# A change to a kernel

A Trainium2 kernel in raw Bass. Each change is traced through the code before it is run; then its result is given, and at the end why.

## The inputs

From the reference program:

~~~python
D_MODEL = 1024
BATCH = 1
SEQ = 256
DEPTH = 1
DA_HEADS = 4
DA_HEAD_DIM = 64
DA_WIDTH = DA_HEADS * 2 * DA_HEAD_DIM
SB_HEADS = 8
SB_HEAD_DIM = 64
SB_WIDTH = SB_HEADS * SB_HEAD_DIM
ROPE_THETA = 10000.0
Q_BLOCK = 128
IN_SIZES = (DA_WIDTH, DA_WIDTH, DA_WIDTH, SB_WIDTH, SB_WIDTH, SB_WIDTH, D_MODEL, D_MODEL)
IN_WIDTH = 3 * DA_WIDTH + 3 * SB_WIDTH + 2 * D_MODEL
N_EXPERTS = 32
TOP_K = 4
D_FF = D_MODEL
SWIGLU_LIMIT = 7.0
SWIGLU_ALPHA = 1.702
MOE_BLOCK = 256
NORM_EPS = 1e-5
kernel_name = "hybrid_diffattn_stickbreak_moe"
_drawn_inputs = setup_inputs
def setup_inputs(seed: int = 0) -> dict:
    key = jax.random.key(seed)
    ks = jax.random.split(key, 24)
    f32 = jnp.float32
    L, D, E, F = DEPTH, D_MODEL, N_EXPERTS, D_FF
    def nrm(k, shape, scale):
        return jax.random.normal(k, shape, f32) * scale
    return {
        "x": nrm(ks[0], (BATCH, SEQ, D), 1.0),
        "norm_mix_g": 1.0 + nrm(ks[1], (L, D), 0.01),
        "w_in": nrm(ks[2], (L, D, IN_WIDTH), D ** -0.5),
        "lambda_q1": nrm(ks[3], (L, DA_HEAD_DIM), 0.1),
        "lambda_k1": nrm(ks[4], (L, DA_HEAD_DIM), 0.1),
        "lambda_q2": nrm(ks[5], (L, DA_HEAD_DIM), 0.1),
        "lambda_k2": nrm(ks[6], (L, DA_HEAD_DIM), 0.1),
        "da_subln_g": 1.0 + nrm(ks[7], (L, 2 * DA_HEAD_DIM), 0.01),
        "w_da_out": nrm(ks[8], (L, DA_WIDTH, D), DA_WIDTH ** -0.5),
        "w_sb_out": nrm(ks[9], (L, SB_WIDTH, D), SB_WIDTH ** -0.5),
        "w_o": nrm(ks[10], (L, D, D), D ** -0.5),
        "norm_ffn_g": 1.0 + nrm(ks[11], (L, D), 0.01),
        "w_router": nrm(ks[12], (L, D, E), D ** -0.5),
        "b_router": nrm(ks[13], (L, E), 0.01),
        "w_gate": nrm(ks[14], (L, E, D, F), D ** -0.5),
        "b_gate": nrm(ks[15], (L, E, F), 0.01),
        "w_up": nrm(ks[16], (L, E, D, F), D ** -0.5),
        "b_up": nrm(ks[17], (L, E, F), 0.01),
        "w_down": nrm(ks[18], (L, E, F, D), F ** -0.5),
        "b_down": nrm(ks[19], (L, E, D), 0.01),
        "norm_final_g": 1.0 + nrm(ks[20], (D,), 0.01),
    }
def setup_inputs(seed=0):
    import zlib
    import numpy as np
    out = dict(_drawn_inputs(seed))
    spreads = {}
    factors = {'lambda_q2': 25.781,
     'da_subln_g': 3.667,
     'b_gate': 21.592,
     'b_up': 31.649,
     'b_down': 51.857,
     'norm_final_g': 200.0,
     'norm_ffn_g': 3.603,
     'b_router': 2.703}
    for name, (base, spread) in spreads.items():
        noise = np.random.default_rng([zlib.crc32(name.encode()), seed]).standard_normal(out[name].shape)
        drawn = base * np.exp(spread * noise) if base else spread * noise
        out[name] = __import__('jax').numpy.asarray(drawn.astype(out[name].dtype))
    for name, factor in factors.items():
        out[name] = (out[name] * factor).astype(out[name].dtype)
    return out
~~~

## The kernel

This version passes the check below. Parts that the changes do not touch are left out, as marked.

~~~python
from contextlib import ExitStack
import numpy as np
import concourse.bass as bass
import concourse.mybir as mybir
from concourse.alu_op_type import AluOpType as ALU
F32 = mybir.dt.float32
BF16 = mybir.dt.bfloat16
I32 = mybir.dt.int32
ACT = mybir.ActivationFunctionType
AX = mybir.AxisListType
P = 128
T = 256
NT = T // P
D = 1024
KC = D // P
HD = 64
HEADS = 8
DA_HEADS = 4
W512 = 512
# ... lines 20 to 40 left out
LAMBDA_INIT = 0.2
LIMIT = 7.0
ALPHA = 1.702
Q_SCALE = HD ** -0.5
MASKED = -1e30
TAKEN = 3e38
BLOCKS = 3 * P
SEG = BLOCKS + 2
C_ID, C_ROPE, C_IOTA, C_SEED = 0, 128, 640, 704
C_MDA = C_SEED + SEG
C_KEEP = C_MDA + 2 * P
# ... lines 52 to 69 left out
class Steps:
    def __init__(self, engine, semaphore, base=0):
        self.engine, self.semaphore, self.base, self.n = engine, semaphore, base, 0
    def step(self, instruction):
        instruction.then_inc(self.semaphore, 1)
        self.n += 1
    def settle(self):
        self.engine.wait_ge(self.semaphore, self.base + self.n)
QB, KB, VB, QA, KA, VA, GA0, GA1, GB0, GB1 = range(10)
STEP_OF_SLOT = [QB, KB, VB, QA, KA, VA, GA0, GA1, GB0, GB1]
# ... lines 80 to 86 stand in the diff
    return 0, 3 if k % 2 else 1, 2
STEP_COLS = {QA: 0, KA: 512, VA: 1024, QB: 1536, KB: 2048, VB: 2560, GA0: 3072, GA1: 3584, GB0: 4096, GB1: 4608}
# ... lines 89 to 101 left out
def build(nc, x_d, first_d, lam_q1, lam_k1, lam_q2, lam_k2, subln_g, norm_ffn_g, w_router, b_router, b_gate, b_up,
          b_down4, norm_final_g, head_d, experts_d, const_d, out_d):
    ctx = ExitStack()
    with ctx:
        def sb(name, cols, dt=F32):
            return ctx.enter_context(nc.sbuf_tensor(name, [P, cols], dt))
        def sem(name):
            return ctx.enter_context(nc.semaphore(name))
        ring = sb("ring", SLOTS_AT_ALL * SLOT_COLS)
# ... lines 111 to 115 left out
        def slot(s, rows, cols):
            return whole(s).rearrange("p (c n) -> p c n", c=rows)
# ... lines 118 to 125 left out
        lam_in = carve(whole(8), 2048 + C_KEEP - C_SEED, 256)
        rope_t = carve(whole(8), 2304 + C_KEEP - C_SEED, 2 * T)
        r_w = carve(whole(9), 0, 4 * (BLOCKS + SEG))
# ... lines 129 to 142 left out
        g_sub = sb("g_sub", 1)
# ... lines 144 to 156 left out
        roots = carve(r_kv, 3 * W512, T)
        inv_rms = carve(r_wt, 512, T)
        hg = r_w[:, 0:2048].rearrange("p (c t) -> p c t", c=KC)
        hT = r_a1[:, :].rearrange("p (c t) -> p c t", c=KC)
# ... lines 161 to 163 left out
        a_sum1, a_sum2 = (spare[:, 3 * D + k * W512:3 * D + (k + 1) * W512].rearrange("p (c t) -> p c t", c=4)
                          for k in range(2))
        a_sum3, a_sum4 = (r_o[:, k * W512:(k + 1) * W512].rearrange("p (c t) -> p c t", c=4) for k in range(2))
# ... lines 167 to 171 left out
        qbT = r_a2[:, 0:1024].rearrange("p (c t) -> p c t", c=4)
        sga = r_a2[:, :].rearrange("p (c t) -> p c t", c=KC)
        hTr = [r[:, :].rearrange("p (c t) -> p c t", c=KC) for r in (xT_r, g_r)]
        xT = xT_r[:, :].rearrange("p (c s) -> p c s", c=KC)
        kbT = r_kv[:, 0:1024].rearrange("p (c t) -> p c t", c=4)
        vb3 = r_kv[:, 1024:2048].rearrange("p (a n) -> p a n", a=NT)
# ... lines 178 to 184 left out
        qaT = r_qa[:, 1024:2048].rearrange("p (c t) -> p c t", c=4)
        sgb = r_qa[:, :].rearrange("p (c t) -> p c t", c=KC)
        braw = r_ob[:, 0:2 * BQ].rearrange("p (w n) -> p w n", w=2)
        bpart = [r[:, lo:lo + BQ].bitcast(BF16).rearrange("p (w n) -> p w n", w=2)
# ... lines 189 to 200 stand in the diff
        s_sum2 = r_ka[:, :].rearrange("p (c n) -> p c n", c=2)
        o_sum1, o_sum2, o_sum3, o_sum4 = (r_tb[:, k * T:(k + 1) * T].rearrange("p (c t) -> p c t", c=2)
                                          for k in range(4))
        diff_w = slot(HEAD_SLOT[11], 4, D)
# ... lines 205 to 226 left out
        lam4, lamv = small[:, 8:12], small[:, 12:14]
        g_sub8 = small[:, 14:15]
# ... lines 229 to 264 left out
        def bank(b, n=1):
            return ps[:, b * W512:(b + n) * W512]
# ... lines 267 to 274 left out
        ld_first, last_rows = [sem(f"ld_first{c}") for c in range(KC)], sem("last_rows")
# ... lines 276 to 283 left out
        ld_vectors, ld_router = sem("ld_vectors"), sem("ld_router")
        ld_bd4, ld_gfin, ld_bias, ld_bias3 = sem("ld_bd4"), sem("ld_gfin"), sem("ld_bias"), sem("ld_bias3")
# ... lines 286 to 288 left out
        dve_own, act_own = sem("dve_own"), sem("act_own")
        rstd_ready = sem("rstd_ready")
        squared, summed, sum_spread, rooted, hg_ready, h_ready = (sem(n) for n in (
# ... lines 292 to 297 stand in the diff
        gate_ready = sem("gate_ready")
        rope_done = sem("rope_done")
# ... lines 300 to 325 left out
        def rounds_after_first(engine, body, before=None, resume=None, after=None):
# ... lines 327 to 341 left out
        def _(sp_):
# ... lines 343 to 347 left out
            def small_loads():
# ... lines 349 to 351 left out
                sp_.dma_start(r_w[:, 2304:2304 + C_END - C_KEEP], const_d[:, C_KEEP:C_END]).then_inc(ld_const2, 16)
                for w, b in enumerate((b_gate, b_up)):
                    sp_.dma_start(braw[:, w, :], b.rearrange("e (q n) -> (e q) n", n=BQ)).then_inc(ld_bias, 16)
                for k, v in enumerate((lam_q1, lam_k1, lam_q2, lam_k2)):
                    sp_.dma_start(lam_in[:, k * HD:(k + 1) * HD], v[0].partition_broadcast(P)).then_inc(ld_vectors, 16)
                sp_.dma_start(g_ffn[:, :], norm_ffn_g).then_inc(ld_vectors, 16)
                sp_.dma_start(g_sub[:, :], subln_g[0].rearrange("(p c) -> p c", c=1)).then_inc(ld_vectors, 16)
            def later_loads():
                sp_.dma_start(br[:, :], b_router[0].partition_broadcast(P)).then_inc(ld_router, 16)
                sp_.dma_start(wr3, w_router.rearrange("(c p) e -> p c e", c=KC)).then_inc(ld_router, 16)
# ... lines 362 to 450 left out
            sp_.wait_ge(*slot_free[HEAD_SLOT[13]])
# ... lines 452 to 478 left out
        def _(pool):
# ... lines 480 to 486 stand in the diff
            nc.gpsimd.tensor_copy(one_b[:, :], stage[:, C_ONEP - C_KEEP:C_ONEP - C_KEEP + P])
            nc.gpsimd.tensor_copy(e3_b[:, :], stage[:, C_E3 - C_KEEP:C_END - C_KEEP]).then_inc(const_cast, 1)
            own = Steps(pool, bias_parts)
            pool.wait_ge(ld_bias, 16 * 2)
            own.step(nc.gpsimd.tensor_copy(bpart[0], braw))
            for k in (1, 2):
                own.settle()
                own.step(nc.gpsimd.tensor_tensor(braw, braw, bpart[k - 1], ALU.subtract))
# ... lines 495 to 503 left out
        def _(act):
            own = Steps(act, act_own)
            act.dma_start(ident, const_d[:, C_ID:C_ID + P]).then_inc(ld_id, 16)
            def root(a, b):
                return nc.scalar.activation(std[:, a:b], ssq[:, a:b], ACT.Sqrt, scale=1.0 / D, bias=eps)
            act.wait_ge(zeroed, 1)
            nc.scalar.activation(table_junk, ones_row, ACT.Sqrt)
            for b in range(2):
                for c in range(4 * b, 4 * b + 4):
                    act.wait_ge(ld_first[c], 16)
                nc.scalar.activation(squares[:, 4 * b:4 * b + 4, :], x_in[:, 4 * b:4 * b + 4, :],
# ... lines 515 to 522 stand in the diff
                return ps[:, (i % 2) * 2 * W512:((i % 2) * 2 + 2) * W512]
            def seven_first_copy(k):
                act.wait_ge(seven_done, 6 * k + 1)
                nc.scalar.copy(result(SEVEN[k], 1, 0), seven_bank(k, 0)).then_inc(seven_first, 1)
            def seven_copies(k):
                seven_first_copy(k)
                seven_second_copy(k)
            def seven_second_copy(k):
# ... lines 531 to 536 stand in the diff
                z = bank(4, 4).rearrange("p (h n) -> p h n", h=4)
                nc.scalar.activation(left_over[:, :, 1:T + 1], z[:, :, 0:T], ACT.Sigmoid, scale=-1.0)
# ... lines 539 to 545 stand in the diff
                nc.scalar.copy(aT, bank(4, 4).rearrange("p (h n) -> p h n", h=4)[:, :, 0:BLOCKS]).then_inc(sb_aT, 1)
            def stick_out(g):
                act.wait_ge(sb_o, g + 1)
# ... lines 549 to 570 stand in the diff
                    act.wait_ge(da_nm, h + 1)
                    nc.scalar.activation(pb[:, h, 0:T], pb[:, h, 0:T], ACT.Exp, bias=nmx[:, h, 0:1],
                                         accum_out=den[:, h, 0:1])
# ... lines 574 to 580 stand in the diff
                for hd, a in ((hd, a) for hd in heads for a in range(NT)):
                    c0 = (hd % 2) * T + a * P
                    junk = 2 * (hd % 2) + a
                    last = nc.scalar.activation(r_w[:, junk_at + junk * P:junk_at + (junk + 1) * P], bank(6 + hd // 2)[:, c0:c0 + P],
                                                ACT.Square,
                                                accum_out=ossq[:, 2 * hd + a:2 * hd + a + 1])
                last.then_inc(da_ssq, 1)
            act.wait_ge(ld_bias3, 16 * 12)
# ... lines 589 to 610 left out
            nc.scalar.activation(oT[:, 0:2, :], bank(4).rearrange("p (c t) -> p c t", c=2), ACT.Copy,
                                 scale=g_sub8).then_inc(oT_act, 1)
# ... lines 613 to 620 left out
            def router_input(a, b, turn):
                act.wait_ge(tx_done, turn)
                act.wait_ge(ld_router, 16 * 2)
                act.wait_ge(ld_vectors, 16 * 6)
# ... lines 625 to 629 left out
            nc.scalar.activation(sq_junk, x3[:, 0, :], ACT.Square, accum_out=ssq[:, 0:1]).then_inc(ssq2_ready, 1)
# ... lines 631 to 634 left out
            nc.scalar.activation(sq_junk[:, 0:W512], x3[:, 1, W512:D], ACT.Square,
                                 accum_out=ssq_half).then_inc(ssq2_ready, 1)
            router_input(1, 1, 3)
            act.wait_ge(ssq2_ready, 2)
            for k, total in enumerate((ssq_third, ssq[:, 1:2])):
                act.wait_ge(x1, 3 + k)
                act.wait_ge(ssq2_ready, 2 + k)
                nc.scalar.activation(sq_junk[:, 0:T], x3[:, 1, k * T:(k + 1) * T], ACT.Square,
                                     accum_out=total).then_inc(ssq2_ready, 1)
            act.wait_ge(ssq2_ready, 4)
            act.wait_ge(bias_ready, 1)
            nc.scalar.activation(std[:, 1:2], ssq[:, 1:2], ACT.Sqrt, scale=1.0 / D, bias=root_bias).then_inc(std2_ready, 1)
            for a in range(NT):
                act.wait_ge(neg_top, a + 1)
                nc.scalar.activation(ex[:, a, :], lg[:, a, 0:E], ACT.Exp, bias=rt[:, 4 + a:5 + a]).then_inc(ex_ready, 1)
# ... lines 650 to 659 left out
            def expert_iteration(i, it, closing=False):
                for q in range(PAIRS_PER_ITER):
# ... lines 662 to 664 left out
                    nc.scalar.activation(sg_s, g_s, ACT.Sigmoid, scale=ALPHA).then_inc(sig_ready, 1)
# ... lines 666 to 683 left out
            for a in range(NT):
                for half in range(2):
                    act.wait_ge(y_added, 2 * a + half + 1)
                    nc.scalar.activation(fin_junk[:, (2 * a + half) * W512:(2 * a + half + 1) * W512],
                                         x3[:, a, half * W512:(half + 1) * W512], ACT.Square,
                                         accum_out=fin_ssq[:, 2 * a + half:2 * a + half + 1]).then_inc(ssq1_ready, 1)
# ... lines 690 to 694 left out
            for half in range(2):
                cols = slice(half * W512, (half + 1) * W512)
                act.wait_ge(fin_g, half + 1)
                nc.scalar.activation(x3[:, 0, cols], xg[:, cols], ACT.Copy,
                                     scale=rstd[:, 0:1]).then_inc(fin_done0, 1)
        @block.vector
        def _(dve):
            own = Steps(dve, dve_own)
            for c in range(KC):
                dve.wait_ge(ld_first[c], 16)
                nc.vector.tensor_scalar(hg[:, c, :], x_in[:, c, :], g_mix[:, c:c + 1], None,
                                        ALU.mult).then_inc(hg_ready, 1)
            for b in range(2):
                dve.wait_ge(squared, b + 1)
                own.step(nc.vector.tensor_tensor(pair_sums[b].rearrange("p (c t) -> p c t", c=2),
                                                 squares[:, 4 * b:4 * b + 2, :], squares[:, 4 * b + 2:4 * b + 4, :],
                                                 ALU.add))
                own.settle()
# ... lines 713 to 755 stand in the diff
                dve.wait_ge(slot_loaded[HEAD_SLOT[i]], 16 * head_turn(i))
                nc.vector.tensor_tensor(b12, b12, b11, ALU.subtract).then_inc(b_sums, 1)
                if k:
                    dve.wait_ge(seven_done, 6 * k - 4)
                dve.wait_ge(b_sums, 4 * k + 1)
                nc.vector.tensor_tensor(b_sum2, b22, b12, ALU.subtract).then_inc(b_sums, 1)
            def later_sums(k):
                (b11, b12), (b21, b22) = blocks_of(SEVEN[k])
                if k:
                    dve.wait_ge(seven_done, 6 * k)
                dve.wait_ge(b_sums, 4 * k + 2)
                nc.vector.tensor_tensor(b_sum3, b_sum2, b11, ALU.subtract).then_inc(b_sums, 1)
                nc.vector.tensor_tensor(b_sum4, b21, b_sum2, ALU.subtract).then_inc(b_sums, 1)
            def add_second(k):
                i = SEVEN[k]
                dve.wait_ge(seven_first, k + 1)
                dve.wait_ge(seven_done, 6 * k + 2)
                nc.vector.tensor_tensor(result(i, 0, 1), seven_bank(k, 1), result(i, 1, 0), ALU.add).then_inc(seven_read, 1)
            def add_fourth(k):
                i = SEVEN[k]
                dve.wait_ge(seven_done, 6 * k + 4)
                nc.vector.tensor_tensor(result(i, 1, 1), seven_bank(k, 1), result(i, 1, 0), ALU.add).then_inc(seven_read, 1)
            def add_fifth(k):
                i = SEVEN[k]
                dve.wait_ge(seven_done, 6 * k + 5)
                dve.wait_ge(seven_read, 5 * k + 2)
                nc.vector.tensor_tensor(result(i, 1, 1), seven_bank(k, 2), result(i, 1, 1), ALU.add).then_inc(seven_read, 1)
            def add_sixth(k):
                i = SEVEN[k]
                dve.wait_ge(seven_done, 6 * k + 6)
                nc.vector.tensor_tensor(result(i, 1, 0), seven_bank(k, 1), result(i, 1, 0), ALU.add).then_inc(seven_read, 1)
            def add_last(k):
                i = SEVEN[k]
                wait_step(i)
# ... lines 790 to 806 stand in the diff
                if g:
                    dve.wait_ge(sb_o, g)
                own.settle()
                nc.vector.memset(left_over[:, :, 0:1], 0.0)
                nc.vector.memset(left_over[:, :, T + 1:T + 2], 0.0).then_inc(sb_gap, 1)
            def stick_scan(g, heads):
                dve.wait_ge(sb_gap, g + 1)
                dve.wait_ge(sb_f, g + 1)
                for hh in heads:
                    own.step(nc.vector.tensor_tensor_scan(left_over[:, hh, 1:SEG], left_over[:, hh, 1:SEG],
                                                          seed[:, 1:SEG], 0.0, ALU.mult, ALU.add))
            def stick_weights(g):
                own.settle()
                dve.wait_ge(sb_beta, g + 1)
                nc.vector.tensor_tensor(zb[:, :, 0:T], zb[:, :, 0:T], left_over[:, :, 0:T], ALU.mult)
                nc.vector.tensor_tensor(zb[:, :, T:BLOCKS], zb[:, :, T:BLOCKS], left_over[:, :, T + 1:SEG - 1],
                                        ALU.mult).then_inc(sb_a, 1)
            def rotate(i, scale):
                dst = step_out[i]
                dve.wait_ge(seven_left, SEVEN.index(i) + 1)
                dve.wait_ge(seven_read, 5 * SEVEN.index(i) + 5)
                x4 = dst.rearrange("p (g w) t -> p g w t", g=2)
                turned = r_tb.rearrange("p (g w t) -> p g w t", g=2, w=2)
                cos, sin = rope_t[:, 0:T], rope_t[:, T:2 * T]
                own.settle()
                for w in range(2):
                    own.step(nc.vector.scalar_tensor_tensor(out=turned[:, :, w, :], in0=x4[:, :, 1 - w, :],
                                                            scalar=(-scale, scale)[w],
                                                            in1=sin.unsqueeze(1).to_broadcast([P, 2, T]), op0=ALU.mult,
                                                            op1=ALU.mult))
                own.settle()
                own.step(nc.vector.scalar_tensor_tensor(out=dst, in0=dst, scalar=scale,
                                                        in1=cos.unsqueeze(1).to_broadcast([P, 4, T]), op0=ALU.mult,
                                                        op1=ALU.mult))
                own.settle()
# ... lines 842 to 891 stand in the diff
            own.step(nc.vector.tensor_tensor(o_sum3, o11, o21, ALU.subtract))
            own.settle()
            own.step(nc.vector.tensor_tensor(o_sum2, o_sum1, o11, ALU.subtract))
            own.settle()
            nc.vector.tensor_tensor(o_sum4, o12, o_sum2, ALU.subtract).then_inc(half_sums, 1)
            dve.wait_ge(slot_loaded[HEAD_SLOT[10]], 16 * 2)
            nc.vector.tensor_tensor(s12, s12, s11, ALU.subtract).then_inc(half_sums, 1)
            def diff_max(heads):
                for h in heads:
# ... lines 901 to 905 left out
                    nc.vector.tensor_tensor_reduce(
                        out=pb[:, h, T:BLOCKS], in0=s[:, T:BLOCKS], in1=mask_da[:, 0:P], scale=1.0, scalar=-3e38,
                        op0=ALU.add, op1=ALU.max, accum_out=mx[:, h, 1:2]).then_inc(da_read, 1)
# ... lines 909 to 911 left out
            def diff_weights(heads):
                for hd in heads:
# ... lines 914 to 917 left out
                    own.step(nc.vector.tensor_scalar(c2[:, hd, :], rden[:, h2, :], lamv[:, 1:2], None, ALU.mult))
# ... lines 919 to 924 left out
                    for a, (lo, hi) in enumerate(spans):
                        last = nc.vector.scalar_tensor_tensor(out=pb[:, h1, lo:hi], in0=pb[:, h1, lo:hi],
# ... lines 927 to 952 stand in the diff
                dve.wait_ge(slot_loaded[HEAD_SLOT[12 + half]], 16 * 2)
            for k in range(2):
                part = w12[:, 2 * k:2 * k + 2, :]
                nc.vector.tensor_tensor(part, part, w11[:, 2 * k:2 * k + 2, :], ALU.subtract).then_inc(w_sums, 1)
            dve.wait_ge(da_ssq, 2)
            nc.vector.tensor_scalar(ossq, ossq, 1.0 / P, NORM_EPS, ALU.mult, ALU.add).then_inc(da_var, 1)
            dve.wait_ge(da_std, 1)
            own.step(nc.vector.reciprocal(orstd, ossq))
# ... lines 961 to 969 left out
            nc.vector.tensor_tensor(s11, s_sum2, s11, ALU.subtract).then_inc(half_sums, 1)
            dve.wait_ge(yb_done, 2)
            nc.vector.tensor_tensor(s21, s21, s_sum2, ALU.subtract).then_inc(half_sums, 1)
            dve.wait_ge(yb_done, 3)
            dve.wait_ge(half_sums, 6)
            nc.vector.tensor_tensor(d_sum2, d22, d12, ALU.subtract).then_inc(half_sums, 1)
# ... lines 976 to 982 left out
            def mix(tokens, features):
# ... lines 984 to 987 left out
                nc.vector.tensor_tensor(to, to, corner(sgb, tokens, features), ALU.add).then_inc(mix_ready, 1)
# ... lines 989 to 1006 left out
            nc.vector.tensor_tensor(e_sum4, e12, e_sum2, ALU.subtract).then_inc(half_sums, 1)
# ... lines 1008 to 1018 left out
            nc.vector.tensor_tensor(d11, d_sum2, d11, ALU.subtract).then_inc(half_sums, 1)
# ... lines 1020 to 1187 left out
            for a in range(NT):
                dve.wait_ge(ex_ready, a + 1)
                own.step(nc.vector.tensor_tensor_reduce(out=ex[:, a, :], in0=ex[:, a, :], in1=mask[:, a, :], scale=1.0,
                                                        scalar=0.0, op0=ALU.mult, op1=ALU.add,
                                                        accum_out=rt[:, 6 + a:7 + a]))
# ... lines 1193 to 1213 left out
            def expert_iteration(i, it, closing=False):
                steps = Steps(dve, dve_own, it * DVE_STEPS_PER_ITER + base)
                for q in range(PAIRS_PER_ITER):
# ... lines 1217 to 1232 left out
                    for half in range(2):
# ... lines 1234 to 1241 left out
                        nc.vector.scalar_tensor_tensor(out=g_s[:, cols], in0=u_s[:, cols], scalar=1.0, in1=g_s[:, cols],
                                                       op0=ALU.add, op1=ALU.mult).then_inc(act_ready, 1)
# ... lines 1244 to 1250 left out
            def next_round(r):
                nc.vector.tensor_scalar(rkx, rkx, -float(SLOTS), None, ALU.add).then_inc(rank_moved, 1)
# ... lines 1253 to 1256 left out
            def add_experts(a):
                for half in range(2):
                    cols = slice(half * W512, (half + 1) * W512)
                    dve.wait_ge(sc_done, rounds * (SC_PER_PAIR * PAIRS) + 2 * a + half)
                    nc.vector.tensor_tensor(x3[:, a, cols], bank(Y_B + 2 * a + half), x3[:, a, cols],
                                            ALU.add).then_inc(y_added, 1)
            def half_bias(a):
                dve.wait_ge(ssq1_ready, 2 * a + 1)
                nc.vector.tensor_scalar(fin_bias[:, a:a + 1], fin_ssq[:, 2 * a:2 * a + 1], 1.0 / D, NORM_EPS, ALU.mult,
                                        ALU.add).then_inc(fin_bias_ready, 1)
# ... lines 1267 to 1271 left out
            for a in range(NT):
                dve.wait_ge(fin_std, a + 1)
                nc.vector.reciprocal(rstd[:, a:a + 1], std[:, a:a + 1]).then_inc(rstd_ready, 1)
# ... lines 1275 to 1281 left out
        @block.tensor
        def _(pe):
# ... lines 1284 to 1302 stand in the diff
                            last = mm(seven_bank(k, g).rearrange("p f t -> p (f t)"), a[:, c, :], b[:, c, :],
                                      start=start and c == 0, stop=c == 3, skip_group_check=True)
                        return last
                    for f in range(2):
                        for c in range(4):
                            last = mm(seven_bank(k, g)[:, f, :], b[:, c, f * P:(f + 1) * P], a[:, c, :],
                                      start=start and f == 0 and c == 0, stop=c == 3, skip_group_check=True)
# ... lines 1310 to 1319 stand in the diff
                    after_first()
                pe.wait_ge(seven_first, k + 1)
# ... lines 1322 to 1332 stand in the diff
                product(1, a22, b_sum4, False).then_inc(seven_done, 1)
# ... lines 1334 to 1339 stand in the diff
                pe.wait_ge(summed, 1)
                mm(bank(0)[:, 0:T], ones, sums[0], start=True, stop=True).then_inc(sum_spread, 1)
            def project_first():
                for c in range(KC):
                    pe.wait_ge(hg_ready, c + 1)
                    for j in range(4):
                        if (c, j) == (KC - 2, 2):
                            spread_sum()
                        last = mm(bank(4 + j)[:, 0:T], w_first[:, c, j * P:(j + 1) * P], hg[:, c, :], start=c == 0,
                                  stop=c == KC - 1)
                last.then_inc(step_done, 1)
            def stick_scores(g):
                for hh in (0, 2):
# ... lines 1353 to 1355 left out
                    for c, rows, z in pair:
                        mm(z[:, T:BLOCKS], qbT[rows, c, P:T], kbT[rows, c, P:T], start=True, stop=True).then_inc(sb_z, 1)
            def stick_turn(g):
                if g == 0:
                    pe.wait_ge(ld_id, 16)
                pe.wait_ge(sb_a, g + 1)
                for hh in range(4):
                    for k in range(3):
                        last = nc.tensor.transpose(bank(4 + hh)[:, k * P:(k + 1) * P], zb[:, hh, k * P:(k + 1) * P], ident)
# ... lines 1365 to 1372 stand in the diff
                    for j, h, o in pair:
                        mm(o, vb3[:, 1, h * HD:(h + 1) * HD], aT[:, j, P:BLOCKS], start=True, stop=False)
                    for j, h, o in pair:
                        last = mm(o[:, 0:P], vb3[:, 0, h * HD:(h + 1) * HD], aT[:, j, 0:P], start=False, stop=True)
                last.then_inc(sb_o, 1)
            pe.wait_ge(zeroed, 1)
# ... lines 1379 to 1397 stand in the diff
                if g == 0:
                    pe.wait_ge(sb_ev, 2)
                else:
                    pe.wait_ge(da_read, 4)
                heads = [(slice(h * (HD // 2), (h + 1) * (HD // 2)), bank(4 + (4 * g + h + 1) % 4)) for h in range(4)]
                for keys, cols, queries in ((slice(0, T), slice(0, T), slice(0, P)),
                                            (slice(P, T), slice(T, BLOCKS), slice(P, T))):
                    for w in range(2):
                        for rows, s in heads:
                            last = mm(s[:, cols], qaT[rows, 2 * g + w, queries], kaT[rows, 2 * g + w, keys],
# ... lines 1408 to 1414 stand in the diff
                    pe.wait_ge(da_wt, hd - 1)
                else:
# ... lines 1417 to 1421 left out
            def first_weights():
                transpose_weights(0)
                transpose_weights(1)
            def head_values(hd):
                pe.wait_ge(da_wt, hd + 1)
                o = bank(6 + hd // 2)[:, (hd % 2) * T:(hd % 2 + 1) * T]
                w = wT[:, hd % 2, :]
                v = va3[:, :, hd * P:(hd + 1) * P]
# ... lines 1430 to 1438 stand in the diff
            transpose_weights(3)
# ... lines 1440 to 1447 stand in the diff
                    for a in range(NT):
                        c0 = (hd % 2) * T + a * P
# ... lines 1450 to 1767 left out
    for n, step in enumerate(STEP_OF_SLOT):
        c0 = STEP_COLS[step]
        if step in (QA, KA):
# ... lines 1771 to 1818 left out
~~~

## The check

Each version is built for the chip and then run in the instruction-level simulator with its race detector on. The run must end, and the outputs must be finite and agree with the reference within bounds. A version can fail by a data race, a semaphore race, a deadlock, NaN or inf, wrong values, a read of memory that it has not written, or a refusal by the build. The simulator fills memory that was never written with NaN and refuses most reads of bytes that still belong to an earlier tile. The race detector takes semaphore waits and drains, with what follows from them, as order. Queue order serves between TensorE's matmuls and transposes, except in the row-tile case below; on another engine it does not order a compute instruction's write after an earlier compute instruction's read, whatever the distance. It also counts as data races, when nothing orders them, two engines on one PSUM bank and 32-partition quadrant, reads included; two matmuls from different row tiles of one tiling mode into one bank and quadrant; and two Pool instructions in which different Q7 cores both read or both write the same 16 partitions, the cores being counted from each operand's start partition. A wait on an engine's compute instruction covers its earlier compute instructions. Most reads of SBUF or PSUM bytes last written under another tensor's name are refused, padding included.

## Change 1, to the kernel above

~~~diff
--- before.py
+++ after.py
@@ -80,7 +80,7 @@
 HEAD_SLOT = {1: 1, 2: 2, 3: 3, 4: 4, 5: 5, 6: 6, 7: 7, 8: 1, 9: 2, 10: 3, 11: 5, 12: 4, 13: 6}
 HEAD_BEFORE = {8: KB, 9: VB, 10: QA, 11: VA, 12: KA, 13: GA0}
 HEAD_ORDER = (1, 2, 3, 5, 6, 7, 4, 8, 9, 10, 12, 11, 13)
-SEVEN = [VB, QA, KA, VA, GA0, GA1, GB0, GB1]
+SEVEN = [KB, VB, QA, KA, VA, GA0, GA1, GB0, GB1]
 def head_turn(n):
     return 2 if n in HEAD_BEFORE else 1
 def seven_banks(k):
@@ -189,12 +189,14 @@
                  for r, lo in ((r_tb, 0), (r_wt, 0), (r_wt, BQ))]
         kaT = r_ka[:, :].rearrange("p (c t) -> p c t", c=4)
         va3 = r_va[:, :].rearrange("p (a n) -> p a n", a=NT)
-        step_out = {VB: vb3, VA: va3, QA: qaT, KA: kaT, GA0: sga[:, 0:4, :], GA1: sga[:, 4:8, :], GB0: sgb[:, 0:4, :],
+        step_out = {KB: kbT, VB: vb3, VA: va3, QA: qaT, KA: kaT, GA0: sga[:, 0:4, :], GA1: sga[:, 4:8, :], GB0: sgb[:, 0:4, :],
                     GB1: sgb[:, 4:8, :]}
         def result(i, tokens, features):
             if i in (VB, VA):
                 return step_out[i][:, tokens, features * T:(features + 1) * T].rearrange("p (f t) -> p f t", f=2)
             return step_out[i][:, 2 * features:2 * features + 2, tokens * P:(tokens + 1) * P]
+        def token_blocks(of):
+            return [of[:, 4 * c:4 * c + 4, a * P:(a + 1) * P] for a in range(NT) for c in range(2)]
         stick_w = slot(HEAD_SLOT[10], 4, D)
         (s11, s12), (s21, s22) = [[stick_w[:, 2 * k:2 * k + 2, n * W512:(n + 1) * W512] for n in range(2)]
                                   for k in range(2)]
@@ -292,6 +294,7 @@
             "squared", "summed", "sum_spread", "rooted", "hg_ready", "h_ready"))
         lam_dot, lam_exp = sem("lam_dot"), sem("lam_exp")
         step_done = sem("step_done")
+        key_sums = sem("key_sums")
         a_sums, b_sums, seven_done, seven_first, seven_read, seven_left = (sem(n) for n in (
             "a_sums", "b_sums", "seven_done", "seven_first", "seven_read", "seven_left"))
         evac = [sem(f"evac{i}") for i in (QB, KB)]
@@ -480,7 +483,16 @@
             nc.gpsimd.memset(eps, NORM_EPS)
             nc.gpsimd.memset(ones, 1.0)
             nc.gpsimd.memset(ones_row, 1.0).then_inc(zeroed, 1)
-            pool.wait_ge(h_ready, 2)
+            keys = Steps(pool, key_sums)
+            a11, a12, a21, a22 = token_blocks(hg)
+            pool.wait_ge(hg_ready, KC)
+            keys.step(nc.gpsimd.tensor_tensor(a_sum1, a21, a22, ALU.add))
+            keys.settle()
+            keys.step(nc.gpsimd.tensor_tensor(a_sum2, a_sum1, a11, ALU.subtract))
+            pool.wait_ge(step_done, QB + 1)
+            keys.step(nc.gpsimd.tensor_tensor(a_sum3, a11, a21, ALU.subtract))
+            keys.settle()
+            keys.step(nc.gpsimd.tensor_tensor(a_sum4, a12, a_sum2, ALU.subtract))
             pool.wait_ge(ld_const2, 16)
             stage = r_w[:, 2304:2304 + C_END - C_KEEP]
             nc.gpsimd.tensor_copy(su_b[:, :], stage[:, C_SU - C_KEEP:C_SU - C_KEEP + P])
@@ -515,8 +527,6 @@
                                      ACT.Square).then_inc(squared, 1)
             act.wait_ge(sum_spread, 1)
             nc.scalar.activation(roots, bank(0)[:, 0:T], ACT.Sqrt, scale=1.0 / D, bias=eps).then_inc(rooted, 1)
-            act.wait_ge(lam_dot, 2)
-            nc.scalar.activation(lam4[:, 2:4], lam4[:, 0:2], ACT.Exp).then_inc(lam_exp, 1)
             def wait_step(i):
                 act.wait_ge(step_done, i + 1)
             def pair_banks(i):
@@ -531,6 +541,9 @@
                 act.wait_ge(seven_done, 6 * k + 3)
                 nc.scalar.copy(result(SEVEN[k], 0, 0), seven_bank(k, 0)).then_inc(seven_left, 1)
             seven_copies(0)
+            seven_copies(1)
+            act.wait_ge(lam_dot, 2)
+            nc.scalar.activation(lam4[:, 2:4], lam4[:, 0:2], ACT.Exp).then_inc(lam_exp, 1)
             def stick_shares(g):
                 act.wait_ge(sb_z, 4 * (g + 1))
                 act.wait_ge(sb_gap, g + 1)
@@ -539,7 +552,7 @@
                 nc.scalar.activation(left_over[:, :, T + 2:SEG], z[:, :, T:BLOCKS], ACT.Sigmoid,
                                      scale=-1.0).then_inc(sb_f, 1)
                 if g == 0:
-                    seven_first_copy(1)
+                    seven_first_copy(2)
                 nc.scalar.activation(zb, z[:, :, 0:BLOCKS], ACT.Sigmoid).then_inc(sb_beta, 1)
             def stick_turned(g):
                 act.wait_ge(sb_t, g + 1)
@@ -549,22 +562,22 @@
                 act.wait_ge(bias_parts, 5)
                 nc.scalar.copy(obT[:, 2 * g:2 * g + 2, :], bank(4).rearrange("p (c t) -> p c t", c=2)).then_inc(sb_ev, 1)
             stick_shares(0)
-            seven_second_copy(1)
+            seven_second_copy(2)
             stick_turned(0)
-            seven_copies(2)
+            seven_copies(3)
             stick_out(0)
-            seven_copies(3)
+            seven_copies(4)
             stick_shares(1)
             def sigmoid_of(i):
                 act.wait_ge(seven_left, SEVEN.index(i) + 1)
                 act.wait_ge(seven_read, 5 * SEVEN.index(i) + 5)
                 nc.scalar.activation(step_out[i], step_out[i], ACT.Sigmoid).then_inc(gate_ready, 1)
-            seven_copies(4)
             seven_copies(5)
+            seven_copies(6)
             sigmoid_of(GA0)
             stick_turned(1)
             stick_out(1)
-            seven_copies(6)
+            seven_copies(7)
             sigmoid_of(GA1)
             def diff_exp(heads):
                 for h in heads:
@@ -574,7 +587,7 @@
                     nc.scalar.activation(pb[:, h, T:BLOCKS], pb[:, h, T:BLOCKS], ACT.Exp, bias=nmx[:, h, 1:2],
                                          accum_out=den[:, h, 1:2]).then_inc(da_e, 1)
             diff_exp(range(0, 4))
-            seven_copies(7)
+            seven_copies(8)
             diff_exp(range(4, 8))
             def head_squares(heads):
                 act.wait_ge(da_o, heads[-1] + 1)
@@ -713,43 +726,10 @@
                 own.step(nc.vector.tensor_tensor(sums[b], pair_sums[b][:, 0:T], pair_sums[b][:, T:2 * T], ALU.add))
             own.settle()
             nc.vector.tensor_tensor(sums[0], sums[0], sums[1], ALU.add).then_inc(summed, 1)
-            dve.wait_ge(rooted, 1)
-            own.step(nc.vector.reciprocal(inv_rms, roots))
-            own.settle()
-            dve.wait_ge(hg_ready, KC)
-            for b in range(2):
-                nc.vector.tensor_tensor(hT[:, 4 * b:4 * b + 4, :], hg[:, 4 * b:4 * b + 4, :],
-                                        inv_rms.unsqueeze(1).to_broadcast([P, 4, T]), ALU.mult).then_inc(h_ready, 1)
-            dve.wait_ge(h_ready, 2)
-            dve.wait_ge(step_done, QB + 1)
-            a11, a12, a21, a22 = (hT[:, 4 * c:4 * c + 4, a * P:(a + 1) * P] for a in range(NT) for c in range(2))
-            own.step(nc.vector.tensor_tensor(a_sum1, a21, a22, ALU.add))
-            own.step(nc.vector.tensor_tensor(a_sum3, a11, a21, ALU.subtract))
-            own.settle()
-            own.step(nc.vector.tensor_tensor(a_sum2, a_sum1, a11, ALU.subtract))
-            own.settle()
-            nc.vector.tensor_tensor(a_sum4, a12, a_sum2, ALU.subtract).then_inc(a_sums, 1)
-            dve.wait_ge(a_sums, 1)
-            dve.wait_ge(ld_vectors, 16 * 6)
-            for k in range(2):
-                nc.vector.tensor_tensor_reduce(
-                    out=r_w[:, 2048 + k * HD:2048 + (k + 1) * HD], in0=lam_in[:, 2 * k * HD:(2 * k + 1) * HD],
-                    in1=lam_in[:, (2 * k + 1) * HD:(2 * k + 2) * HD], scale=1.0, scalar=0.0, op0=ALU.mult, op1=ALU.add,
-                    accum_out=lam4[:, k:k + 1]).then_inc(lam_dot, 1)
-            dve.wait_ge(lam_exp, 1)
-            own.step(nc.vector.tensor_tensor(lamv[:, 0:1], lam4[:, 2:3], lam4[:, 3:4], ALU.subtract))
-            own.step(nc.vector.tensor_scalar(g_sub8, g_sub[:, :], 1.0 - LAMBDA_INIT, None, ALU.mult))
-            own.settle()
-            own.step(nc.vector.tensor_scalar(lamv[:, 1:2], lamv[:, 0:1], LAMBDA_INIT, -1.0, ALU.add, ALU.mult))
-            own.settle()
             def wait_step(i):
                 dve.wait_ge(step_done, i + 1)
             def pair_banks(i):
                 return ps[:, (i % 2) * 2 * W512:((i % 2) * 2 + 2) * W512]
-            wait_step(QB)
-            nc.vector.scalar_tensor_tensor(out=qbT, in0=bank(4, 4).rearrange("p (j n) -> p j n", j=4)[:, :, 0:T],
-                                           scalar=Q_SCALE, in1=inv_rms.unsqueeze(1).to_broadcast([P, 4, T]),
-                                           op0=ALU.mult, op1=ALU.mult).then_inc(evac[QB], 1)
             def block_sums(k):
                 i = SEVEN[k]
                 (b11, b12), (b21, b22) = blocks_of(i)
@@ -790,17 +770,55 @@
                 nc.vector.tensor_tensor(result(i, 0, 1), seven_bank(k, 2), result(i, 0, 1), ALU.add).then_inc(seven_read, 1)
             block_sums(0)
             later_sums(0)
-            wait_step(KB)
-            nc.vector.scalar_tensor_tensor(out=kbT, in0=bank(2, 2).rearrange("p (j t) -> p j t", j=4), scalar=1.0,
-                                           in1=inv_rms.unsqueeze(1).to_broadcast([P, 4, T]), op0=ALU.mult,
-                                           op1=ALU.mult).then_inc(evac[KB], 1)
             add_second(0)
-            block_sums(1)
+            dve.wait_ge(rooted, 1)
+            own.step(nc.vector.reciprocal(inv_rms, roots))
+            own.settle()
+            dve.wait_ge(hg_ready, KC)
+            for b in range(2):
+                nc.vector.tensor_tensor(hT[:, 4 * b:4 * b + 4, :], hg[:, 4 * b:4 * b + 4, :],
+                                        inv_rms.unsqueeze(1).to_broadcast([P, 4, T]), ALU.mult).then_inc(h_ready, 1)
             add_fourth(0)
             add_fifth(0)
+            a11, a12, a21, a22 = token_blocks(hT)
+            dve.wait_ge(h_ready, 2)
+            dve.wait_ge(key_sums, 4)
+            own.step(nc.vector.tensor_tensor(a_sum1, a21, a22, ALU.add))
+            own.settle()
+            own.step(nc.vector.tensor_tensor(a_sum2, a_sum1, a11, ALU.subtract))
+            nc.vector.tensor_tensor(a_sum3, a11, a21, ALU.subtract).then_inc(a_sums, 1)
             add_sixth(0)
+            block_sums(1)
+            add_last(0)
+            own.settle()
+            nc.vector.tensor_tensor(a_sum4, a12, a_sum2, ALU.subtract).then_inc(a_sums, 1)
             later_sums(1)
-            add_last(0)
+            add_second(1)
+            nc.vector.scalar_tensor_tensor(out=qbT, in0=bank(4, 4).rearrange("p (j n) -> p j n", j=4)[:, :, 0:T],
+                                           scalar=Q_SCALE, in1=inv_rms.unsqueeze(1).to_broadcast([P, 4, T]),
+                                           op0=ALU.mult, op1=ALU.mult).then_inc(evac[QB], 1)
+            add_fourth(1)
+            dve.wait_ge(seven_left, 1)
+            dve.wait_ge(seven_read, 5)
+            nc.vector.tensor_tensor(kbT, kbT, inv_rms.unsqueeze(1).to_broadcast([P, 4, T]),
+                                    ALU.mult).then_inc(evac[KB], 1)
+            add_fifth(1)
+            block_sums(2)
+            add_sixth(1)
+            dve.wait_ge(ld_vectors, 16 * 6)
+            for k in range(2):
+                nc.vector.tensor_tensor_reduce(
+                    out=r_w[:, 2048 + k * HD:2048 + (k + 1) * HD], in0=lam_in[:, 2 * k * HD:(2 * k + 1) * HD],
+                    in1=lam_in[:, (2 * k + 1) * HD:(2 * k + 2) * HD], scale=1.0, scalar=0.0, op0=ALU.mult, op1=ALU.add,
+                    accum_out=lam4[:, k:k + 1]).then_inc(lam_dot, 1)
+            later_sums(2)
+            add_last(1)
+            dve.wait_ge(lam_exp, 1)
+            own.step(nc.vector.tensor_tensor(lamv[:, 0:1], lam4[:, 2:3], lam4[:, 3:4], ALU.subtract))
+            own.step(nc.vector.tensor_scalar(g_sub8, g_sub[:, :], 1.0 - LAMBDA_INIT, None, ALU.mult))
+            own.settle()
+            own.step(nc.vector.tensor_scalar(lamv[:, 1:2], lamv[:, 0:1], LAMBDA_INIT, -1.0, ALU.add, ALU.mult))
+            own.settle()
             dve.wait_ge(ld_const, 16 * 3)
             dve.wait_ge(const_cast, 1)
             def stick_gaps(g):
@@ -842,50 +860,50 @@
                 own.step(nc.vector.tensor_tensor(dst, dst, r_tb.rearrange("p (c t) -> p c t", c=4), ALU.add))
                 nc.vector.engine_nop().then_inc(rope_done, 1)
             stick_gaps(0)
-            add_second(1)
+            add_second(2)
             stick_scan(0, range(4))
-            add_fourth(1)
-            add_fifth(1)
-            stick_weights(0)
-            block_sums(2)
-            add_sixth(1)
-            add_last(1)
-            later_sums(2)
-            add_second(2)
-            block_sums(3)
             add_fourth(2)
             add_fifth(2)
+            stick_weights(0)
+            block_sums(3)
             add_sixth(2)
+            add_last(2)
             later_sums(3)
-            add_last(2)
-            dve.wait_ge(ld_bias3, 16 * 12)
-            rotate(QA, Q_SCALE)
             add_second(3)
             block_sums(4)
             add_fourth(3)
             add_fifth(3)
-            stick_gaps(1)
             add_sixth(3)
             later_sums(4)
             add_last(3)
-            rotate(KA, 1.0)
+            dve.wait_ge(ld_bias3, 16 * 12)
+            rotate(QA, Q_SCALE)
             add_second(4)
             block_sums(5)
             add_fourth(4)
             add_fifth(4)
-            stick_scan(1, range(2))
+            stick_gaps(1)
             add_sixth(4)
             later_sums(5)
             add_last(4)
-            stick_scan(1, range(2, 4))
+            rotate(KA, 1.0)
             add_second(5)
-            stick_weights(1)
+            block_sums(6)
             add_fourth(5)
             add_fifth(5)
-            block_sums(6)
+            stick_scan(1, range(2))
             add_sixth(5)
             later_sums(6)
             add_last(5)
+            stick_scan(1, range(2, 4))
+            add_second(6)
+            stick_weights(1)
+            add_fourth(6)
+            add_fifth(6)
+            block_sums(7)
+            add_sixth(6)
+            later_sums(7)
+            add_last(6)
             dve.wait_ge(sb_ev, 2)
             dve.wait_ge(rope_done, 2)
             own.step(nc.vector.tensor_tensor(o_sum1, o21, o22, ALU.add))
@@ -927,26 +945,26 @@
                                                               scalar=rden[:, h1, a:a + 1], in1=pb[:, h2, lo:hi],
                                                               op0=ALU.mult, op1=ALU.add)
                     last.then_inc(da_w, 1)
-            add_second(6)
+            add_second(7)
             diff_max(range(0, 4))
-            add_fourth(6)
-            block_sums(7)
-            add_fifth(6)
+            add_fourth(7)
+            block_sums(8)
+            add_fifth(7)
             diff_weights((0,))
-            add_sixth(6)
-            later_sums(7)
-            add_last(6)
+            add_sixth(7)
+            later_sums(8)
+            add_last(7)
             diff_max(range(4, 8))
-            add_second(7)
+            add_second(8)
             diff_weights((1,))
             dve.wait_ge(half_sums, 2)
             nc.vector.tensor_tensor(s_sum2, s22, s12, ALU.subtract).then_inc(half_sums, 1)
-            add_fourth(7)
+            add_fourth(8)
             diff_weights((2,))
-            add_fifth(7)
-            add_sixth(7)
+            add_fifth(8)
+            add_sixth(8)
             diff_weights((3,))
-            add_last(7)
+            add_last(8)
             dve.wait_ge(slot_loaded[HEAD_SLOT[11]], 16 * 2)
             nc.vector.tensor_tensor(d12, d12, d11, ALU.subtract).then_inc(half_sums, 1)
             for half in range(2):
@@ -1284,19 +1302,16 @@
             mm = nc.tensor.matmul
             def wait_slot(n):
                 pe.wait_ge(slot_loaded[HEAD_SLOT[n]], 16 * head_turn(n))
-            def project_keys():
-                wait_slot(KB)
-                w = slot(HEAD_SLOT[KB], KC, W512)
-                for j in range(4):
-                    for c in range(KC):
-                        last = mm(bank(2 + j // 2)[:, (j % 2) * T:(j % 2 + 1) * T], w[:, c, j * P:(j + 1) * P],
-                                  hg[:, c, :], start=c == 0, stop=c == KC - 1)
-                last.then_inc(step_done, 1)
             def project(k, after_first=None, after_fourth=None, after_sixth=None):
                 i = SEVEN[k]
                 wait_slot(i)
                 (b11, b_sum1), (b21, b22) = blocks_of(i)
-                a11, a12, a21, a22 = (hT[:, 4 * c:4 * c + 4, a * P:(a + 1) * P] for a in range(NT) for c in range(2))
+                a11, a12, a21, a22 = token_blocks(hT if k else hg)
+                def sums_ready(n):
+                    if k:
+                        pe.wait_ge(a_sums, 2 if n == 4 else 1)
+                    else:
+                        pe.wait_ge(key_sums, n)
                 def product(g, a, b, start):
                     if i in (VB, VA):
                         for c in range(4):
@@ -1310,10 +1325,12 @@
                     return last
                 if k:
                     pe.wait_ge(seven_left, k)
+                    pe.wait_ge(h_ready, 2)
                 else:
-                    pe.wait_ge(h_ready, 2)
+                    pe.wait_ge(hg_ready, KC)
+                    pe.wait_ge(rooted, 1)
                 product(0, a11, b11, True).then_inc(seven_done, 1)
-                pe.wait_ge(a_sums, 1)
+                sums_ready(2)
                 pe.wait_ge(b_sums, 4 * k + 2)
                 product(1, a_sum2, b_sum2, True).then_inc(seven_done, 1)
                 if after_first:
@@ -1322,11 +1339,10 @@
                 product(0, a12, b21, False).then_inc(seven_done, 1)
                 pe.wait_ge(seven_read, 5 * k + 1)
                 pe.wait_ge(b_sums, 4 * k + 3)
+                sums_ready(3)
                 product(1, a_sum3, b_sum3, False).then_inc(seven_done, 1)
                 if after_fourth:
                     after_fourth()
-                if k == 0:
-                    pe.wait_ge(evac[KB], 1)
                 product(2, a_sum1, b_sum1, True).then_inc(seven_done, 1)
                 pe.wait_ge(seven_read, 5 * k + 2)
                 pe.wait_ge(b_sums, 4 * k + 4)
@@ -1334,6 +1350,7 @@
                 if after_sixth:
                     after_sixth()
                 pe.wait_ge(seven_read, 5 * k + 3)
+                sums_ready(4)
                 product(2, a_sum4, b22, False).then_inc(step_done, 1)
             def spread_sum():
                 pe.wait_ge(zeroed, 1)
@@ -1365,8 +1382,8 @@
                 last.then_inc(sb_t, 1)
             def stick_values(g):
                 pe.wait_ge(sb_aT, g + 1)
-                pe.wait_ge(seven_left, 1)
-                pe.wait_ge(seven_read, 5)
+                pe.wait_ge(seven_left, 2)
+                pe.wait_ge(seven_read, 10)
                 for hh in (0, 2):
                     pair = [(j, 4 * g + j, bank(4)[j % 2 * HD:(j % 2 + 1) * HD, (j // 2) * T:(j // 2 + 1) * T])
                             for j in (hh, hh + 1)]
@@ -1379,19 +1396,21 @@
             for _ in range(START_FILL):
                 mm(bank(1)[:, 0:P], ones, ones, start=True, stop=True)
             project_first()
-            project_keys()
             project(0)
+            project(1)
+            pe.wait_ge(evac[QB], 1)
+            pe.wait_ge(evac[KB], 1)
             stick_scores(0)
-            project(1)
+            project(2)
             stick_turn(0)
-            project(2)
+            project(3)
             stick_values(0)
             def second_scores():
                 pe.wait_ge(sb_ev, 1)
                 stick_scores(1)
-            project(3, after_fourth=second_scores)
-            project(4)
-            project(5, after_fourth=lambda: stick_turn(1))
+            project(4, after_fourth=second_scores)
+            project(5)
+            project(6, after_fourth=lambda: stick_turn(1))
             stick_values(1)
             pe.wait_ge(rope_done, 2)
             def diff_scores(g):
@@ -1408,7 +1427,7 @@
                                       start=w == 0, stop=w == 1)
                             if cols.start and w == 1:
                                 last.then_inc(da_s, 1)
-            project(6, after_first=lambda: diff_scores(0), after_sixth=lambda: diff_scores(1))
+            project(7, after_first=lambda: diff_scores(0), after_sixth=lambda: diff_scores(1))
             def transpose_weights(hd):
                 pe.wait_ge(da_w, hd + 1)
                 if hd >= 2:
@@ -1430,9 +1449,9 @@
                 mm(o[:, 0:P], w[:, 0:P], v[:, 0], start=True, stop=False)
                 mm(o[:, 0:P], w[:, P:T], v[:, 1], start=False, stop=True)
                 mm(o[:, P:T], w[:, T:BLOCKS], v[:, 1], start=True, stop=True).then_inc(da_o, 1)
-            project(7, after_fourth=first_weights)
-            pe.wait_ge(seven_left, 4)
-            pe.wait_ge(seven_read, 20)
+            project(8, after_fourth=first_weights)
+            pe.wait_ge(seven_left, 5)
+            pe.wait_ge(seven_read, 25)
             head_values(0)
             transpose_weights(2)
             head_values(1)
@@ -1440,8 +1459,8 @@
             head_values(2)
             head_values(3)
             wait_slot(10)
-            pe.wait_ge(seven_left, 8)
-            pe.wait_ge(seven_read, 40)
+            pe.wait_ge(seven_left, 9)
+            pe.wait_ge(seven_read, 45)
             def transpose_outputs():
                 pe.wait_ge(on_ready, 1)
                 for hd in range(DA_HEADS):
~~~

### Trace

1. The hunks in order.
 - `SEVEN` gains KB at index 0, so every other index moves by one. Bank parity (`return 0, 3 if k % 2 else 1, 2`) flips for each step.
 - `step_out[KB]` is `kbT`, in `r_kv[:, 0:1024]`; `token_blocks` is new.
 - Semaphore `key_sums` is new.
 - Pool builds four sums of `hg` in `a_sum1..4` (`spare` columns 3072 to 4095, `r_o` columns 0 to 1023); its `h_ready` wait goes.
 - ACT: `seven_copies(0)` and `(1)` come before the lambda Exp, and later indices move.
 - DVE: `inv_rms`, `hT`, the `hT` sums, `qbT`, the `kbT` scaling and the lambda work move between the adds of k=0 and k=1.
 - PE: `project_keys` goes, `project(0)` reads `hg`, and the waits on `seven_left` and `seven_read` grow.

2. Step counts. QB=0, KB=1, VB=2. `project_first` brings `step_done` to 1, `project(0)` to 2, `project(1)` to 3 and `project(8)` to 10. `wait_step(i)` waits for i+1, which matches the new order. `HEAD_SLOT[1]` is 1, so KB has a slot. Its host columns are 2048 on, written by the same loop as VB's. The removed key projection read that slot as `slot(..., KC, W512)`. The body of `blocks_of` is left out.

3. Is the key product right with unscaled `hg`? The row scale belongs to the token and commutes with a product over channels. `kbT` is [P, 4, T] with tokens innermost, and `inv_rms.unsqueeze(1)` broadcasts over the four rows. `result(KB, tokens, features)` puts tokens in the last axis and features in rows, as the non-V branch of `product` does. The values are right.

4. Pool sums. `keys` counts a_sum1 as 1, a_sum2 as 2, a_sum3 as 3 and a_sum4 as 4. a_sum2 reads a_sum1 after `settle` at 1, and a_sum4 reads a_sum2 after `settle` at 3. All operands start at partition 0, so each Q7 core stays on its own partitions. Both inputs and the output are SBUF, legal for GpSimd. `hg` is complete by `pool.wait_ge(hg_ready, KC)`.

5. PE in `project(0)`. Product 2 (a_sum2) follows `sums_ready(2)`, product 4 (a_sum3) follows `sums_ready(3)`, product 5 (a_sum1) is already covered, and product 7 (a_sum4) follows `sums_ready(4)`. For k>=1 the first three are ready at `a_sums` 1, since that increment sits on a_sum3, the last of the three on DVE. a_sum4 has `a_sums` 2. Every count is reachable.

6. Does DVE overwrite the key sums while PE still reads them? The new a_sum1, a_sum2 and a_sum3 are issued after `add_fifth(0)`, which waited `seven_done` 5. Products 2, 4 and 5 are therefore complete, and those are the readers of the three. Pool's own reads end at `key_sums` 4, which DVE waits for. The new a_sum4 follows `add_last(0)`, hence `step_done` 2. `own.settle()` stands before its read of a_sum2. Closed.

7. PSUM. Bank 0 holds the squared sum until ACT reads it; `pe.wait_ge(rooted, 1)` stands before product 1 of `project(0)`. `project(0)` uses banks 0, 1, 2 and `project(1)` uses 0, 3, 2. Bank 0 is rewritten after `seven_left` 1. Bank 2 at product 5 of k=1 follows `seven_read` 6, which includes `add_last(0)`, the fifth read. Bank 1 at k=2 is likewise behind all reads of k=0. Banks 4 to 7 hold QB until `evac[QB]`, and `stick_scores(0)` now has that wait in plain view. The removed `evac[KB]` wait inside `project` guarded the key data that `project_keys` put in banks 2 and 3, and `project_keys` is gone.

8. Does the parity flip collide at the tail? `project(8)` uses bank 1 where the old last step used 3. Scores use 4 to 7 and head values 6 and 7. The bank of `transpose_weights` is left out; nothing printed puts it in 1.

9. `roots` is `r_kv` column 1536 on, the start of `vb3[:, 1, 0:256]`. ACT's first VB copy now comes early. It waits for `seven_done` 7, and PE's `project(1)` waited for `h_ready` 2, which DVE gives after the reciprocal settled. The KB copies write columns below 1024 only. Closed.

10. `r_w` holds `hg` in 0 to 2047, the lambda scratch in 2048 to 2175 and the constants from 2304. Its size of 4*(384+386) columns suggests that the stick buffers lie over it. `stick_gaps(0)` comes after `step_done` 2 (PE reads of `hg`), `key_sums` 4 (Pool reads), `h_ready` 2 (DVE reads), `lam_exp` and `const_cast`. ACT's writes follow `sb_z`, which follows both evacuations.

11. The Pool wait lost with `h_ready`: the bias parts go to `r_tb[:, 0:256]` and `r_wt[:, 0:512]`, while `inv_rms` is `r_wt` 512 to 767. They are disjoint. Pool's `step_done` 1 implies that PE passed `summed` and finished reading `sums[0]`, since matmuls complete in order.

12. In-place chains for k=0. `add_fifth` waits `seven_read` 2. `add_sixth` has `seven_done` 6, behind PE's `seven_read` 2, so both readers of result(1,0) are done. `add_last` has `step_done` 2, behind `seven_read` 3. The `kbT` scaling waits `seven_left` 1 and `seven_read` 5; at that point DVE has issued seven such increments, in order. k=1 gives 6 to 10 in the same way, and k=8 ends at 45, the value PE waits for.

13. Cycles? DVE before `lam_exp`: `add_sixth(1)` needs `seven_done` 12, which needs `b_sums` 8 and `seven_read` 7, both earlier on DVE. ACT needs only `seven_done` 9 before `lam_dot`. `project(2)` sits behind `evac[QB]` and `evac[KB]`, both given before `block_sums(2)`. `later_sums(2)` wants 12, already there. In the middle, `stick_gaps(1)` wants `sb_o` 1, given after `project(3)`; `second_scores` in `project(4)` wants `sb_ev` 1, which ACT gives before `seven_copies(4)`. At the end, `diff_scores` in `project(7)` wants `sb_ev` 2, given before `seven_copies(7)`. No cycle.

14. QA is at index 2 and rotated after `add_last(3)`; KA is at 3, rotated after `add_last(4)`. `stick_values` waits 2 and 10 for VB at index 1, and `head_values` waits 5 and 25 for VA at index 4. All match.

15. Early writes. `block_sums(0)` and Pool's a_sum1 and a_sum2 no longer wait for `step_done` 1. Do `b_sum2..4` or `spare` columns 3072 on lie over `w_first` or `x_in`? Those declarations are left out. Pool keeps the `step_done` wait only before the `r_o` pair, which fits first-step data lying in `r_o`, but it proves nothing about `spare`. Open.

16. `own` loses one step: two counted `a_sum` steps instead of three. The expert part uses `base`, whose definition is left out; `own.settle` itself tracks n.

17. Weighing. All printed counts, banks and orderings close. The riskiest new access is DVE's overwrite of the key sums while PE runs `project(0)`, closed by the `seven_done` 5 wait in `add_fifth(0)` and by `wait_step` in `add_last(0)`. What remains is the unseen placement in step 15, which would be a data race. The forecast is a pass.

Verdict before the run: it passes the check (chance of passing: 70 in 100).

### Result

The version passed the check. It also gave the right result on a Trainium2 chip.

## Why change 1 passed

A near version failed with a data race:

~~~text
RaceCondition: Single-core race (core 0)
WRITE(ring) without proper synchronization with prior op READ(ring) which is Pool instruction #12, but this WRITE is only synchronized with Pool instructions through #11.
Prior Instruction I-561 :  PL TensorTensor wait:S[key_sums]>=3 out=[dt.float32@ring_set+36352:[[49152, 128], [1, 512]]] in=[dt.float32@ring_set+21504:[[49152, 128], [256, 4], [1, 128]], dt.float32@ring_set+15872:[[49152, 128], [1, 512]]] op=AluOpType.subtract  update:S[key_sums]++1
[cut]
~~~

From that version to this one:

~~~diff
--- before.py
+++ after.py
@@ -783,4 +783,5 @@
             a11, a12, a21, a22 = token_blocks(hT)
             dve.wait_ge(h_ready, 2)
+            dve.wait_ge(key_sums, 4)
             own.step(nc.vector.tensor_tensor(a_sum1, a21, a22, ALU.add))
             own.settle()
~~~

The tightest place is `a_sum2`, which two engines build in turn. Pool's key version is read by PE in the second product and also by Pool's own last step, `keys.step(nc.gpsimd.tensor_tensor(a_sum4, a12, a_sum2, ALU.subtract))`. DVE then writes its version, from `hT`, over the same bytes.

The PE reads are over by then, because `add_fifth(0)` waits for `seven_done` 5. That wait carries `key_sums` only to 3, through `sums_ready(3)` before the fourth product. `sums_ready(4)` stands before the seventh product, and DVE meets that product only in `add_last(0)`, after its `a_sum2` write. The added `dve.wait_ge(key_sums, 4)` is what covers Pool's last read.

The near version lacks exactly that line. Its message names I-561, a Pool subtract waiting for `key_sums` 3, with one input of four rows of 128 and one contiguous input of 512 columns at `ring_set+15872`. This is the `a_sum4` step. The "through #11" fits `a_sum3`, increment 3. The writer is cut from the message; DVE's `a_sum2` write is the likely one. DVE's `a_sum4` write is already behind `add_last(0)`.

The deciding rule comes from the check and the message: a write needs semaphore order after another engine's earlier read. The passing version also gave the right result on the chip; the near version on a chip is not run.

The trace in hindsight. The forecast was right. Step 6 decided it: "Pool's own reads end at `key_sums` 4, which DVE waits for" names the wait whose absence made the near version race. 

Step 17 names the overwrite "while PE runs `project(0)`" as the riskiest access and cites `add_fifth(0)` and `add_last(0)`; the near run shows that the narrow margin was Pool's read, closed by the `key_sums` wait.

The result settles the doubt of step 15 about `spare` lying over `w_first` or `x_in`: no race was reported. It also settles the unseen bank of `transpose_weights` in step 8 and `blocks_of` in step 2. Step 10 rested partly on a guess about the layout of `r_w`.

To carry over. When a second engine takes over scratch buffers that one engine fills and another consumes, check the filling engine's own later reads too: here the consumer's progress proved `key_sums` 3, while the last Pool read of `a_sum2` ends at 4.
